# A change to a kernel

A Trainium2 kernel in Tile. Each change is traced through the code before it is run; then its result is given, and at the end why.

## The inputs

From the reference program:

~~~python
D_MODEL = 1024
BATCH = 1
SEQ = 256
DEPTH = 2
HEAD_DIM = 64
H_MLA = 8
H_MOBA = 8
MLA_WIDTH = H_MLA * HEAD_DIM
MOBA_WIDTH = H_MOBA * HEAD_DIM
D_MIX = MLA_WIDTH + MOBA_WIDTH
Q_LORA = 256
KV_LORA = 128
NOPE_DIM = 64
ROPE_DIM = 32
V_DIM = HEAD_DIM
QK_DIM = NOPE_DIM + ROPE_DIM
ROPE_THETA = 10000.0
MOBA_BLOCK = 256
MOBA_TOPK = 3
Q_BLOCK = 128
MOBA_Q_CHUNK = 64
N_BUCKETS = 32
REL_MAX_DIST = 4096
EPS = 1e-6
IN_SPLITS = (Q_LORA, KV_LORA, ROPE_DIM, MLA_WIDTH, MOBA_WIDTH, MOBA_WIDTH, MOBA_WIDTH, MOBA_WIDTH)
IN_OFFSETS = (Q_LORA,
              Q_LORA + KV_LORA,
              Q_LORA + KV_LORA + ROPE_DIM,
              Q_LORA + KV_LORA + ROPE_DIM + MLA_WIDTH,
              Q_LORA + KV_LORA + ROPE_DIM + MLA_WIDTH + MOBA_WIDTH,
              Q_LORA + KV_LORA + ROPE_DIM + MLA_WIDTH + 2 * MOBA_WIDTH,
              Q_LORA + KV_LORA + ROPE_DIM + MLA_WIDTH + 3 * MOBA_WIDTH)
kernel_name = "hybrid_mla_moba_adaln_block"
def setup_inputs(seed: int = 0) -> dict:
    key = jax.random.key(seed)
    ks = jax.random.split(key, 20)
    f32 = jnp.float32
    nrm = lambda k, shape, s: jax.random.normal(k, shape, f32) * s
    return {
        "x": nrm(ks[0], (BATCH, SEQ, D_MODEL), 1.0),
        "c": nrm(ks[1], (BATCH, D_MODEL), 1.0),
        "positions": jnp.broadcast_to(jnp.arange(SEQ, dtype=jnp.int32), (BATCH, SEQ)),
        "norm_g": 1.0 + nrm(ks[2], (DEPTH, D_MODEL), 0.05),
        "w_ada": nrm(ks[3], (DEPTH, D_MODEL, 3 * D_MODEL), 0.5 * D_MODEL ** -0.5),
        "b_ada": nrm(ks[4], (DEPTH, 3 * D_MODEL), 0.01),
        "w_in": nrm(ks[5], (DEPTH, D_MODEL, D_IN), D_MODEL ** -0.5),
        "mla_q_norm_g": 1.0 + nrm(ks[6], (DEPTH, Q_LORA), 0.05),
        "mla_w_uq": nrm(ks[7], (DEPTH, Q_LORA, H_MLA * QK_DIM), Q_LORA ** -0.5),
        "mla_kv_norm_g": 1.0 + nrm(ks[8], (DEPTH, KV_LORA), 0.05),
        "mla_w_ukv": nrm(ks[9], (DEPTH, KV_LORA, H_MLA * (NOPE_DIM + V_DIM)), KV_LORA ** -0.5),
        "mla_q_g": 1.0 + nrm(ks[10], (DEPTH, QK_DIM), 0.05),
        "mla_k_g": 1.0 + nrm(ks[11], (DEPTH, QK_DIM), 0.05),
        "moba_q_g": 1.0 + nrm(ks[12], (DEPTH, HEAD_DIM), 0.05),
        "moba_k_g": 1.0 + nrm(ks[13], (DEPTH, HEAD_DIM), 0.05),
        "w_out": nrm(ks[14], (DEPTH, D_MIX, D_MODEL), D_MIX ** -0.5),
        "rel_bias": nrm(ks[15], (N_BUCKETS, H_MOBA), 0.5),
    }
def setup_inputs(seed=0):
    import zlib
    import numpy as np
    out = dict(_drawn_inputs(seed))
    spreads = {}
    factors = {'norm_g': 7.515,
     'b_ada': 8.0,
     'mla_q_norm_g': 8.0,
     'mla_kv_norm_g': 8.0,
     'mla_q_g': 8.0,
     'mla_k_g': 8.0,
     'moba_q_g': 8.0,
     'moba_k_g': 8.0,
     'rel_bias': 3.187}
    for name, (base, spread) in spreads.items():
        noise = np.random.default_rng([zlib.crc32(name.encode()), seed]).standard_normal(out[name].shape)
        drawn = base * np.exp(spread * noise) if base else spread * noise
        out[name] = __import__('jax').numpy.asarray(drawn.astype(out[name].dtype))
    for name, factor in factors.items():
        out[name] = (out[name] * factor).astype(out[name].dtype)
    return out
~~~

## The kernel

This version passes the check below. Parts that the changes do not touch are left out, as marked.

~~~python
from contextlib import ExitStack
import numpy as np
import concourse.bass as bass
import concourse.tile as tile
from concourse import mybir
from concourse._compat import with_exitstack
from concourse.masks import make_identity
F32 = mybir.dt.float32
F32R = mybir.dt.float32r
I32 = mybir.dt.int32
AF = mybir.ActivationFunctionType
ALU = mybir.AluOpType
AX = mybir.AxisListType
PSUM = bass.MemoryType.PSUM
S = 256
NT = 2
D = 1024
KT = 8
DEPTH = 2
H = 8
HD = 64
QKD = 96
EPS = 1e-6
NEG = -1e38
# ... lines 25 to 109 stand in the diff
    for bits in (8, 19, 30):
        v = np.floor(rest * 2.0 ** bits) / 2.0 ** bits
        parts.append(float(v))
        rest -= v
    parts.append(float(np.float32(rest)))
    for i in range(2):
        V.tensor_scalar(kk[:, i], angf, float(np.float32(1.0 / two_pi)), 0.25 * i, op0=ALU.mult, op1=ALU.add)
        V.tensor_copy(rr[:, i], angf)
    V.tensor_scalar(kk, kk, MAGIC, MAGIC, op0=ALU.add, op1=ALU.subtract)
    V.tensor_scalar(kh, kk, 1.0 / 4096.0, MAGIC, op0=ALU.mult, op1=ALU.add)
    V.tensor_scalar(kh, kh, MAGIC, 4096.0, op0=ALU.subtract, op1=ALU.mult)
    V.tensor_tensor(kl, kk, kh, op=ALU.subtract)
    for v in parts:
        for k in (kh, kl):
            V.scalar_tensor_tensor(rr, k, -v, rr, op0=ALU.mult, op1=ALU.add)
# ... lines 125 to 183 stand in the diff
    def plan(key, src, c0, n):
        pieces.extend((key, a, src, c0, n) for a in range(KT // 2))
    def emit_pieces(upto):
        while emitted[0] < min(upto, len(pieces)):
            key, a, src, c0, n = pieces[emitted[0]]
            nm = f"{key[0]}{key[1]}_{a}"
            raw = wp.tile([128, 2, 512], F32, tag="raw", bufs=RAW, name=f"raw_{nm}")
            hi = wp.tile([128, 2, 512], F32R, tag="whi", bufs=8, name=f"whi_{nm}")
            lo = wp.tile([128, 2, 512], F32R, tag="wlo", bufs=8, name=f"wlo_{nm}")
            nc.sync.dma_start(raw[:, :, 0:n], src[a * 256:(a + 1) * 256, c0:c0 + n]
# ... lines 194 to 198 left out
    def piece(key, a):
        if (key, a) not in halves:
            emit_pieces(next(i for i, p in enumerate(pieces) if p[:2] == (key, a)) + 1)
        i, hi, lo = halves[key, a]
        emit_pieces(i + 1 + AHEAD)
        return hi, lo
    def mm3(o, xh, xl, wh, wl, start, stop):
        T.matmul(o, lhsT=xh, rhs=wh, start=start, stop=False)
        T.matmul(o, lhsT=xh, rhs=wl, start=False, stop=False)
        T.matmul(o, lhsT=xl, rhs=wh, start=False, stop=stop)
# ... lines 209 to 214 stand in the diff
        plan(("bv", l), w_in[l], C_VB, 512)
        for a in range(KT // 2):
            for i in range(2):
                pieces.append(((f"o{i}", l), a, w_out[l], 512 * i, 512))
    ss = [cp.tile([128, 16], F32, name=f"ss{l}") for l in range(DEPTH)]
    gate = [None, None]
# ... lines 221 to 234 stand in the diff
                                  .rearrange("(k p) n -> p k n", p=128))
                for i in range(4):
                    T.matmul(p_[32 * i:32 * i + 32, 0:256], lhsT=crep[:, 4 * a + i], rhs=st[:, i],
# ... lines 238 to 244 stand in the diff
    def ada_ss(l, w, j):
        acc = wp.tile([128, 512], F32, tag="acc", bufs=2, name=f"acc{l}{j}{w}")
        c0 = w * D + j * 512
        for a in range(4):
            st = wp.tile([128, 2, 512], F32, tag="raw", bufs=RAW, name=f"ada_{l}{j}{w}{a}")
            nc.sync.dma_start(st, w_ada[l, a * 256:(a + 1) * 256, c0:c0 + 512]
                              .rearrange("(k p) n -> p k n", p=128))
            for i in range(2):
                k = 2 * a + i
                if k == 0:
                    V.tensor_scalar(acc, st[:, 0], cs[:, 0:1], None, op0=ALU.mult)
# ... lines 256 to 262 stand in the diff
        ss_finish(l, w, 4 * j, p_, 4)
    def ada_gate(l):
        g_ = cp.tile([128, D], F32, tag="gate", bufs=1, name=f"gate{l}")
        gate[l] = g_
        for j in range(2):
            acc = wp.tile([128, 512], F32, tag="acc", bufs=2, name=f"acg{l}{j}")
            c0 = 2 * D + j * 512
            G.memset(acc, 0.0)
            G.dma_start(acc[0:1], b_ada[l:l + 1, c0:c0 + 512])
            for a in range(4):
                st = wp.tile([128, 2, 512], F32, tag="raw", bufs=RAW, name=f"adag_{l}{j}{a}")
                nc.sync.dma_start(st, w_ada[l, a * 256:(a + 1) * 256, c0:c0 + 512]
                                  .rearrange("(k p) n -> p k n", p=128))
                for i in range(2):
# ... lines 277 to 283 stand in the diff
        main = list(main)
        fill = [list(f) for f in fill]
        done = [0] * len(fill)
        for i, step in enumerate(main):
            step()
            for n, f in enumerate(fill):
                while done[n] < len(f) * (i + 1) / len(main):
                    f[done[n]]()
                    done[n] += 1
    def steps(gen, n):
        return [lambda: next(gen, None)] * n
    h_hi = cp.tile([128, KT, S], F32R, name="h_hi")
    h_lo = cp.tile([128, KT, S], F32R, name="h_lo")
    ga_hi = cp.tile([128, 4, S], F32R, name="ga_hi")
    ga_lo = cp.tile([128, 4, S], F32R, name="ga_lo")
    def g_hi(j, t):
        return (ga_hi if j < 4 else h_hi)[:, j, tok(t)]
# ... lines 301 to 365 stand in the diff
        va = sp.tile([128, NT, H, HD], F32, tag="va", bufs=1, name=f"va{l}")
        cT = sp.tile([128, 3, S], F32, tag="cT", bufs=1, name=f"cT{l}")
        kr = sp.tile([128, NT, 32], F32, tag="kr", bufs=1, name=f"kr{l}")
        krq = sp.tile([128, NT], F32, tag="krq", bufs=1, name=f"krq{l}")
        sg = sp.tile([128, KT, S], F32, tag="sg", bufs=1, name=f"sg{l}")
        uq = []
        for k in range(2):
            u_ = sp.tile([128, 768], F32, tag=("bqT", "bkT")[k], bufs=1, name=f"uq{l}{k}")
            nc.sync.dma_start(u_, mla_w_uq[l, k * 128:(k + 1) * 128])
            uq.append(u_)
        ukv = sp.tile([128, 1024], F32, tag="vb", bufs=1, name=f"ukv{l}")
# ... lines 377 to 399 stand in the diff
                V.tensor_tensor(o.rearrange("p h (o f) -> p h o f", o=2),
                                src[:, :, 16 * half:16 * half + 16].unsqueeze(2).to_broadcast([128, nh, 2, 16]),
                                rope[:, i, l, t, half].rearrange("p (o f) -> p o f", o=2).unsqueeze(1)
                                .to_broadcast([128, nh, 2, 16]), op=ALU.mult)
# ... lines 404 to 410 stand in the diff
                             p_[0:QKD].rearrange("p (h t) -> p h t", h=4), AF.Copy,
                             scale=vec[0:QKD, col:col + 1])
        def mla_q(t):
            qn = sp.tile([128, H, QKD], F32, tag="qn", bufs=2, name=f"qn{l}{t}")
            rp = sp.tile([128, H, 32], F32, tag="rp", bufs=1, name=f"rp{l}{t}")
            sq = sp.tile([128, H, QKD], F32, tag="sq", bufs=1, name=f"sq{l}{t}")
            s8 = sp.tile([128, H], F32, tag="s8", bufs=2, name=f"s8{l}{t}")
# ... lines 418 to 508 stand in the diff
                             rhs=PT[:, hh, b], start=(b == 0), stop=(b == nb - 1))
            gf = oT[:, 0:128]
# ... lines 511 to 589 stand in the diff
    for i in range(384):
        d = 255 - i
        b = 32 if d < 0 else d if d < 16 else 16 + int((d >= edges).sum())
        oh[b, i] = 1.0
    return oh
# ... lines 595 to 600 left out
def kernel(**inputs):
# ... lines 602 to 604 left out
    arrays, args = {}, []
    given = [(n, np.ascontiguousarray(inputs[n])) for n in _INS]
    for name, a in given + [("onehot", _onehot()), ("invf", _INVF)]:
        arrays[f"in_{name}_dram"] = a
        args.append(nc.dram_tensor(f"in_{name}_dram", a.shape, mybir.dt.from_np(a.dtype),
                                   kind="ExternalInput").ap())
    args.append(nc.dram_tensor("out_0_dram", (1, S, D), F32, kind="ExternalOutput").ap())
# ... lines 612 to 615 left out
~~~

## The check

Each version is built for the chip and then run in the instruction-level simulator with its race detector on. The run must end, and the outputs must be finite and agree with the reference within bounds. A version can fail by a data race, a semaphore race, a deadlock, NaN or inf, wrong values, a read of memory that it has not written, or a refusal by the build. The simulator fills memory that was never written with NaN and refuses most reads of bytes that still belong to an earlier tile. Tile gives a tile its slot at its first write; tiles of one tag take their slots in the order in which the code first writes them, while other ready work may be reordered; a deadlock over slots is found when the kernel is built.

## Change 1, to the kernel above

~~~diff
--- before.py
+++ after.py
@@ -25,85 +25,87 @@
 MAGIC = 12582912.0
 PI = 3.1415925
 RAW = 4
-AHEAD = 3
+AHEAD = 4
 C_A, W_A = 0, 416
 C_GA, C_QB, C_KB, C_VB, C_GB = 416, 928, 1440, 1952, 2464
-V_NG, V_B, V_QN, V_KN, V_MQ, V_MK, V_BQ, V_BK, N_V = 0, 16, 48, 52, 54, 56, 58, 60, 62
+V_NG, V_B, N_A = 0, 16, 48
+V_QN, V_KN, V_MQ, V_MK, V_BQ, V_BK, N_B = 0, 4, 6, 8, 10, 12, 14
+EXP_SET = "natural_log_exp_and_others"
 @with_exitstack
 def trunk(ctx, tc, x, c, positions, norm_g, w_ada, b_ada, w_in, mla_q_norm_g, mla_w_uq,
           mla_kv_norm_g, mla_w_ukv, mla_q_g, mla_k_g, moba_q_g, moba_k_g, w_out, rel_bias,
           onehot, invf, out):
     nc = tc.nc
     pool = lambda name, bufs, **kw: ctx.enter_context(tc.tile_pool(name=name, bufs=bufs, **kw))
+    ctx.enter_context(tc.manual_schedule())
     cp = pool("cp", 1)
     wp = pool("wp", 1)
     sp = pool("sp", 1)
     pp = pool("pp", 1, space=PSUM)
     dp = pool("dp", 1, space=bass.MemoryType.DRAM)
     V, A, T, G = nc.vector, nc.scalar, nc.tensor, nc.gpsimd
-    def ps(tag, bufs, name, shape=(128, 512)):
-        return pp.tile(list(shape), F32, tag=tag, bufs=bufs, name=name)
-    mm = lambda name: ps("mm", 4, name)
-    tr = lambda name: ps("tr", 4, name)
-    tmp = wp.tile([128, 1024], F32, tag="raw", bufs=RAW, name="tmp")
-    c8 = tmp[0:8, 0:128]
+    def bank(name):
+        return pp.tile([128, 512], F32, tag="ps", bufs=8, name=name)
+    tmp = sp.tile([128, 1024], F32, tag="sg", bufs=1, name="tmp")
+    c8, rows_a, rows_b = tmp[0:8, 0:128], tmp[0:N_A, 128:256], tmp[0:N_B, 256:384]
+    invf_s, pos_f = tmp[:, 384:400], tmp[:, 400:400 + NT]
+    ang = tmp[:, 416:448].rearrange("p (t f) -> p t f", t=NT)
+    grope = tmp[:, 448:448 + 64 * DEPTH].rearrange("p (i l f) -> p i l f", i=2, l=DEPTH)
+    rr, kk, kh, kl, sc = (tmp[:, 576 + 64 * i:640 + 64 * i].rearrange("p (s f) -> p s f", s=2) for i in range(5))
+    pos_i = cp.tile([128, NT], I32, name="pos_i")
+    xs = cp.tile([128, NT, D], F32, name="xs")
     A.dma_start(c8, c[0].rearrange("(k p) -> k p", p=128))
-    xs = cp.tile([128, NT, D], F32, name="xs")
+    A.dma_start(pos_i, positions[0].rearrange("(t p) -> p t", p=128))
+    A.dma_start(invf_s, bass.AP(tensor=invf.tensor, offset=invf.offset, ap=[[0, 128], [1, 16]]))
+    A.dma_start(rows_a[V_NG:V_NG + 16], norm_g.rearrange("l (k p) -> (l k) p", p=128))
+    for l in range(DEPTH):
+        A.dma_start(rows_a[V_B + 16 * l:V_B + 16 * l + 16], b_ada[l, 0:2 * D].rearrange("(k p) -> k p", p=128))
     for t in range(NT):
         nc.sync.dma_start(xs[:, t], x[0, t * 128:(t + 1) * 128, :])
-    pos_i = cp.tile([128, NT], I32, name="pos_i")
-    G.dma_start(pos_i, positions[0].rearrange("(t p) -> p t", p=128))
-    invf_s = tmp[:, 416:432]
-    G.dma_start(invf_s, bass.AP(tensor=invf.tensor, offset=invf.offset, ap=[[0, 128], [1, 16]]))
     ident = cp.tile([128, 128], F32, name="ident")
     make_identity(nc, ident)
-    ones = cp.tile([128, 128], F32, name="ones")
-    G.memset(ones, 1.0)
-    rows = tmp[0:N_V, 128:256]
-    G.memset(rows, 1.0)
-    A.dma_start(rows[V_NG:V_NG + 16], norm_g.rearrange("l (k p) -> (l k) p", p=128))
-    for l in range(DEPTH):
-        A.dma_start(rows[V_B + 16 * l:V_B + 16 * l + 16],
-                    b_ada[l, 0:2 * D].rearrange("(k p) -> k p", p=128))
-    G.dma_start(rows[V_QN:V_QN + 4], mla_q_norm_g.rearrange("l (k p) -> (l k) p", p=128))
-    G.dma_start(rows[V_KN:V_KN + 2], mla_kv_norm_g)
-    G.dma_start(rows[V_MQ:V_MQ + 2, 0:64], mla_q_g[:, 0:64])
-    G.dma_start(rows[V_MK:V_MK + 2, 0:64], mla_k_g[:, 0:64])
-    for a in (0, 64):
-        G.dma_start(rows[V_BQ:V_BQ + 2, a:a + 64], moba_q_g)
-        G.dma_start(rows[V_BK:V_BK + 2, a:a + 64], moba_k_g)
-    grope = tmp[:, 256:256 + 64 * DEPTH].rearrange("p (i l f) -> p i l f", i=2, l=DEPTH)
+    sel = cp.tile([128, 1], F32, name="sel")
+    G.memset(sel, 0.0)
+    for i in range(4):
+        G.memset(sel[32 * i:32 * i + 1], 1.0)
+    eps_s = cp.tile([128, 1], F32, name="eps_s")
+    G.memset(eps_s, EPS)
+    G.memset(rows_b, 1.0)
+    G.dma_start(rows_b[V_QN:V_QN + 4], mla_q_norm_g.rearrange("l (k p) -> (l k) p", p=128))
+    G.dma_start(rows_b[V_KN:V_KN + 2], mla_kv_norm_g)
+    G.dma_start(rows_b[V_MQ:V_MQ + 2, 0:64], mla_q_g[:, 0:64])
+    G.dma_start(rows_b[V_MK:V_MK + 2, 0:64], mla_k_g[:, 0:64])
     for i, g in enumerate((mla_q_g, mla_k_g)):
         for l in range(DEPTH):
             G.dma_start(grope[:, i, l], bass.AP(tensor=g.tensor, offset=g.offset + l * QKD + 64,
                                                 ap=[[0, 128], [1, 32]]))
-    oh_s = wp.tile([33, 384], F32, tag="raw", bufs=RAW, name="oh_s")
-    G.dma_start(oh_s, onehot)
+    for a in (0, 64):
+        G.dma_start(rows_b[V_BQ:V_BQ + 2, a:a + 64], moba_q_g)
+        G.dma_start(rows_b[V_BK:V_BK + 2, a:a + 64], moba_k_g)
+    ones = cp.tile([128, 128], F32, name="ones")
+    G.memset(ones, 1.0)
     rb_s = cp.tile([33, H], F32, name="rb_s")
     G.memset(rb_s, NEG)
     G.dma_start(rb_s[0:32], rel_bias)
-    ct_ps = tr("ct_ps")
+    oh_s = sp.tile([33, 384], F32, tag="PT", bufs=3, name="oh_s")
+    G.dma_start(oh_s, onehot)
+    cmask = cp.tile([128, S], F32, name="cmask")
+    G.memset(cmask, 0.0)
+    G.affine_select(out=cmask, in_=cmask, pattern=[[-1, S]], compare_op=ALU.is_ge, fill=NEG,
+                    base=128, channel_multiplier=1)
+    flip = cp.tile([128, 128], F32, name="flip")
+    G.memset(flip, 0.0)
+    G.affine_select(out=flip, in_=flip, pattern=[[1, 128]], compare_op=ALU.not_equal, fill=1.0,
+                    base=-127, channel_multiplier=1)
+    ct_ps = bank("ct_ps")
     T.transpose(ct_ps[:, 0:8], c8, ident[0:8, 0:8])
     cs = cp.tile([128, KT], F32, name="cs")
     A.activation(cs, ct_ps[:, 0:8], AF.Silu)
     crep = cp.tile([128, KT, 32], F32, name="crep")
     V.tensor_copy(crep, cs.unsqueeze(2).to_broadcast([128, KT, 32]))
-    sel = cp.tile([128, 1], F32, name="sel")
-    G.memset(sel, 0.0)
-    for i in range(4):
-        G.memset(sel[32 * i:32 * i + 1], 1.0)
-    vt_ps = tr("vt_ps")
-    T.transpose(vt_ps[:, 0:N_V], rows, ident[0:N_V, 0:N_V])
-    vec = cp.tile([128, N_V], F32, name="vec")
-    V.tensor_copy(vec, vt_ps[:, 0:N_V])
-    V.tensor_scalar(vec[:, V_MQ:V_MQ + 2], vec[:, V_MQ:V_MQ + 2], QKD ** -0.5, None, op0=ALU.mult)
-    V.tensor_scalar(vec[:, V_BQ:V_BQ + 2], vec[:, V_BQ:V_BQ + 2], HD ** -0.5, None, op0=ALU.mult)
-    pos_f = tmp[:, 432:432 + NT]
     V.tensor_copy(pos_f, pos_i)
-    ang = tmp[:, 384:416].rearrange("p (t f) -> p t f", t=NT)
     V.tensor_tensor(ang, pos_f.unsqueeze(2).to_broadcast([128, NT, 16]),
                     invf_s.unsqueeze(1).to_broadcast([128, NT, 16]), op=ALU.mult)
-    rr, kk, kh, kl, sc = (tmp[:, 448 + 64 * i:512 + 64 * i].rearrange("p (s f) -> p s f", s=2) for i in range(5))
     angf = ang.rearrange("p t f -> p (t f)")
     two_pi = 2.0 * np.pi
     parts, rest = [], two_pi
@@ -125,59 +127,57 @@
     V.tensor_scalar(rr[:, 1], rr[:, 1], float(np.float32(0.5 * np.pi)), None, op0=ALU.add)
     V.tensor_scalar(rr, rr, PI, -PI, op0=ALU.min, op1=ALU.max)
     A.activation(sc, rr, AF.Sin)
-    loaded = [None]
-    def load_exp():
-        loaded[0] = A.preload_act_table_set("natural_log_exp_and_others")
-        tc.keep_in_program_order(loaded[0])
-    def act(*args, **kw):
-        tc.add_manual_dep(A.activation(*args, **kw).ins, loaded[0].ins.name,
-                          mybir.DependencyInfo(mybir.DependencyClass.NoSync, mybir.DependencyReason.DATA),
-                          reason="table")
-    load_exp()
+    A.preload_act_table_set(EXP_SET)
+    vec_a = cp.tile([128, N_A], F32, name="vec_a")
+    vec = cp.tile([128, N_B], F32, name="vec")
+    def columns(dst, src, n):
+        p_ = bank("vec_ps")
+        T.transpose(p_[:, 0:n], src, ident[0:n, 0:n])
+        V.tensor_copy(dst, p_[:, 0:n])
     rope = cp.tile([128, 2, DEPTH, NT, 2, 32], F32, name="rope")
-    sc4 = sc.rearrange("p s (t f) -> p s t f", t=NT)
-    for i in range(2):
-        for l in range(DEPTH):
-            for half, out_half, s, sign in ((0, 0, 1, 1.0), (0, 1, 0, 1.0), (1, 0, 0, -1.0), (1, 1, 1, 1.0)):
-                V.scalar_tensor_tensor(
-                    rope[:, i, l, :, half, 16 * out_half:16 * out_half + 16], sc4[:, s], sign,
-                    grope[:, i, l, 16 * half:16 * half + 16].unsqueeze(1).to_broadcast([128, NT, 16]),
-                    op0=ALU.mult, op1=ALU.mult)
-    cmask = cp.tile([128, S], F32, name="cmask")
-    G.memset(cmask, 0.0)
-    G.affine_select(out=cmask, in_=cmask, pattern=[[-1, S]], compare_op=ALU.is_ge, fill=NEG,
-                    base=128, channel_multiplier=1)
-    e_ps = tr("e_ps")
-    T.matmul(e_ps[0:H, 0:384], lhsT=rb_s, rhs=oh_s, start=True, stop=True)
-    e_sb = wp.tile([H, 384], F32, tag="raw", bufs=RAW, name="e_sb")
-    A.copy(e_sb, e_ps[0:H, 0:384])
+    def rope_tables():
+        columns(vec, rows_b, N_B)
+        V.tensor_scalar(vec[:, V_MQ:V_MQ + 2], vec[:, V_MQ:V_MQ + 2], QKD ** -0.5, None, op0=ALU.mult)
+        V.tensor_scalar(vec[:, V_BQ:V_BQ + 2], vec[:, V_BQ:V_BQ + 2], HD ** -0.5, None, op0=ALU.mult)
+        sc4 = sc.rearrange("p s (t f) -> p s t f", t=NT)
+        for i in range(2):
+            for l in range(DEPTH):
+                for half, out_half, s, sign in ((0, 0, 1, 1.0), (0, 1, 0, 1.0), (1, 0, 0, -1.0), (1, 1, 1, 1.0)):
+                    V.scalar_tensor_tensor(
+                        rope[:, i, l, :, half, 16 * out_half:16 * out_half + 16], sc4[:, s], sign,
+                        grope[:, i, l, 16 * half:16 * half + 16].unsqueeze(1).to_broadcast([128, NT, 16]),
+                        op0=ALU.mult, op1=ALU.mult)
+    bt = cp.tile([128, H, S], F32, name="bt")
     e_d = dp.tile([H, 384], F32, name="e_d")
-    nc.sync.dma_start(e_d, e_sb)
-    flip = tmp[:, 768:896]
-    G.memset(flip, 0.0)
-    G.affine_select(out=flip, in_=flip, pattern=[[1, 128]], compare_op=ALU.not_equal, fill=1.0,
-                    base=-127, channel_multiplier=1)
-    bt = cp.tile([128, H, S], F32, name="bt")
-    for i in range(2):
-        br = wp.tile([128, 4, S], F32, tag="raw", bufs=RAW, name=f"br{i}")
-        nc.sync.dma_start(br, bass.AP(tensor=e_d.tensor, offset=e_d.offset + i * 4 * 384,
-                                      ap=[[1, 128], [384, 4], [1, S]]))
-        for g in range(2):
-            p_ = tr(f"bt{i}{g}")
-            T.matmul(p_, lhsT=flip, rhs=br[:, 2 * g:2 * g + 2].rearrange("p h j -> p (h j)"),
-                     start=True, stop=True)
-            A.copy(bt[:, 4 * i + 2 * g:4 * i + 2 * g + 2], p_.rearrange("p (h j) -> p h j", h=2))
+    def bias_1():
+        e_ps = bank("e_ps")
+        T.matmul(e_ps[0:H, 0:384], lhsT=rb_s, rhs=oh_s, start=True, stop=True)
+        e_sb = sp.tile([H, 384], F32, tag="PT", bufs=3, name="e_sb")
+        A.copy(e_sb, e_ps[0:H, 0:384])
+        A.dma_start(e_d, e_sb)
+        br = []
+        for i in range(4):
+            b_ = sp.tile([128, 2, S], F32, tag="P", bufs=4, name=f"br{i}")
+            A.dma_start(b_, bass.AP(tensor=e_d.tensor, offset=e_d.offset + i * 2 * 384,
+                                    ap=[[1, 128], [384, 2], [1, S]]))
+            br.append(b_)
+        return br
+    def bias_2(br, i):
+        p_ = bank(f"bt{i}")
+        T.matmul(p_, lhsT=flip, rhs=br[i].rearrange("p h j -> p (h j)"), start=True, stop=True)
+        A.copy(bt[:, 2 * i:2 * i + 2], p_.rearrange("p (h j) -> p h j", h=2))
     def rsqrt(r, ssq, n):
         shp = list(r.shape)
-        m = sp.tile(shp, F32, tag="rs_m", bufs=3, name="rs_m")
-        u = sp.tile(shp, F32, tag="rs_u", bufs=3, name="rs_u")
-        V.tensor_scalar(m, ssq, 1.0 / n, EPS, op0=ALU.mult, op1=ALU.add)
-        act(u, m, AF.Ln)
-        act(r, u, AF.Exp, scale=-0.5)
-        V.tensor_tensor(u, r, r, op=ALU.mult)
-        V.tensor_tensor(u, u, m, op=ALU.mult)
-        V.tensor_scalar(u, u, -0.5, 1.5, op0=ALU.mult, op1=ALU.add)
-        V.tensor_tensor(r, r, u, op=ALU.mult)
+        hm = sp.tile(shp, F32, tag="rs_m", bufs=4, name="rs_m")
+        u = sp.tile(shp, F32, tag="rs_u", bufs=4, name="rs_u")
+        A.activation(u, ssq, AF.Ln, scale=1.0 / n, bias=eps_s)
+        A.activation(r, u, AF.Exp, scale=-0.5)
+        V.tensor_scalar(hm, ssq, -0.5 / n, -0.5 * EPS, op0=ALU.mult, op1=ALU.add)
+        def newton():
+            V.tensor_tensor(u, r, r, op=ALU.mult)
+            V.tensor_tensor(u, u, hm, op=ALU.mult)
+            V.scalar_tensor_tensor(r, u, 1.5, r, op0=ALU.add, op1=ALU.mult)
+        return newton
     def bc(ap, n):
         return ap.unsqueeze(len(ap.shape)).to_broadcast(list(ap.shape) + [n])
     pieces, emitted, halves = [], [0], {}
@@ -209,6 +209,8 @@
     for l in range(DEPTH):
         plan(("a", l), w_in[l], C_A, W_A)
         plan(("ga", l), w_in[l], C_GA, 512)
+        if l == 0:
+            pieces[:] = [pieces[4 * (i % 2) + i // 2] for i in range(8)]
         plan(("gb", l), w_in[l], C_GB, 512)
         plan(("bq", l), w_in[l], C_QB, 512)
         plan(("bk", l), w_in[l], C_KB, 512)
@@ -221,14 +223,15 @@
     def ss_finish(l, w, j, p_, n):
         o = ss[l][:, w * 8 + j:w * 8 + j + n]
         b0 = V_B + 16 * l + w * 8 + j
-        V.tensor_tensor(o, p_[:, 0:n], vec[:, b0:b0 + n], op=ALU.add)
+        V.tensor_tensor(o, p_[:, 0:n], vec_a[:, b0:b0 + n], op=ALU.add)
         if w == 1:
-            V.scalar_tensor_tensor(o, o, 1.0, vec[:, V_NG + 8 * l + j:V_NG + 8 * l + j + n],
+            V.scalar_tensor_tensor(o, o, 1.0, vec_a[:, V_NG + 8 * l + j:V_NG + 8 * l + j + n],
                                    op0=ALU.add, op1=ALU.mult)
     def ss_first(j):
+        evs = []
         for w in (1, 0):
             c0 = w * D + j * 256
-            p_ = tr(f"ada0{j}{w}")
+            p_ = bank(f"ada0{j}{w}")
             for a in range(2):
                 st = wp.tile([128, 4, 256], F32, tag="raw", bufs=RAW, name=f"ada0{j}{w}{a}")
                 nc.sync.dma_start(st, w_ada[0, a * 512:(a + 1) * 512, c0:c0 + 256]
@@ -238,7 +241,9 @@
                              start=(a == 0), stop=(a == 1))
             ev = wp.tile([128, 256], F32, tag="acc", bufs=2, name=f"ev{j}{w}")
             A.copy(ev, p_[:, 0:256])
-            q_ = tr(f"adas0{j}{w}")
+            evs.append(ev)
+        for w, ev in zip((1, 0), evs):
+            q_ = bank(f"adas0{j}{w}")
             for b in range(2):
                 T.matmul(q_[:, b:b + 1], lhsT=ev[:, b * 128:(b + 1) * 128], rhs=sel, start=True, stop=True)
             ss_finish(0, w, 2 * j, q_, 2)
@@ -256,7 +261,7 @@
                 else:
                     V.scalar_tensor_tensor(acc, st[:, i], cs[:, k:k + 1], acc, op0=ALU.mult, op1=ALU.add)
             yield
-        p_ = tr(f"adas{l}{j}{w}")
+        p_ = bank(f"adas{l}{j}{w}")
         for b in range(4):
             T.matmul(p_[:, b:b + 1], lhsT=acc[:, b * 128:(b + 1) * 128], rhs=ones[:, 0:1],
                      start=True, stop=True)
@@ -277,7 +282,7 @@
                     k = 2 * a + i
                     V.scalar_tensor_tensor(acc, st[:, i], cs[:, k:k + 1], acc, op0=ALU.mult, op1=ALU.add)
                 yield
-            p_ = tr(f"adag{l}{j}")
+            p_ = bank(f"adag{l}{j}")
             T.matmul(p_, lhsT=ones, rhs=acc, start=True, stop=True)
             A.copy(g_[:, j * 512:(j + 1) * 512], p_)
     def run(main, *fill):
@@ -301,65 +306,68 @@
     def g_lo(j, t):
         return (ga_lo if j < 4 else h_lo)[:, j, tok(t)]
     xrs = []
-    def xr_new(l):
-        xrs[:] = [sp.tile([128, NT, D], F32, tag="qT", bufs=1, name=f"xr{l}")]
     def tok(t):
         return slice(t * 128, (t + 1) * 128)
     def x_norm(l, t):
         ssx = sp.tile([128, 1], F32, tag="ssx", bufs=2, name=f"ssx{l}{t}")
         rx = sp.tile([128, 1], F32, tag="rx", bufs=2, name=f"rx{l}{t}")
         A.activation(xrs[0][:, t], xs[:, t], AF.Square, accum_out=ssx)
-        rsqrt(rx, ssx, D)
+        newton = rsqrt(rx, ssx, D)
+        yield
+        newton()
         V.tensor_scalar(xrs[0][:, t], xs[:, t], rx, None, op0=ALU.mult)
+        yield
     def h_T(l, t, k0, nk):
-        p_ = tr(f"htr{l}{t}{k0}")
+        p_ = bank(f"htr{l}{t}{k0}")
         hf = p_.rearrange("p (k t) -> p k t", k=4)
         for i in range(nk):
-            T.transpose(p_[:, i * 128:(i + 1) * 128], xrs[0][:, t, (k0 + i) * 128:(k0 + i + 1) * 128], ident)
+            T.transpose(hf[:, i], xrs[0][:, t, (k0 + i) * 128:(k0 + i + 1) * 128], ident)
         for i in range(nk):
             k = k0 + i
-            V.tensor_scalar(hf[:, i], hf[:, i], ss[l][:, 8 + k:9 + k],
-                            ss[l][:, k:k + 1], op0=ALU.mult, op1=ALU.add)
+            V.tensor_scalar(hf[:, i], hf[:, i], ss[l][:, 8 + k:9 + k], ss[l][:, k:k + 1],
+                            op0=ALU.mult, op1=ALU.add)
         A.copy(h_hi[:, k0:k0 + nk, tok(t)], hf[:, 0:nk])
         V.tensor_tensor(h_lo[:, k0:k0 + nk, tok(t)], hf[:, 0:nk], h_hi[:, k0:k0 + nk, tok(t)].bitcast(F32),
                         op=ALU.subtract)
-    def proj_steps(key, n, o, ts_=range(NT)):
-        def step(a):
-            hi, lo = piece(key, a)
-            for i in range(2):
-                for t in ts_:
-                    k = 2 * a + i
-                    mm3(o[t][:, 0:n], h_hi[:, k, tok(t)], h_lo[:, k, tok(t)], hi[:, i, 0:n], lo[:, i, 0:n],
-                        k == 0, k == KT - 1)
-        return [lambda a=a: step(a) for a in range(KT // 2)]
-    def gate_steps(key, o):
-        def step(a):
-            hi, lo = piece(key, a)
-            for i in range(2):
-                k = 2 * a + i
-                for j in range(4):
-                    js = slice(j * 128, (j + 1) * 128)
-                    oj = o[j // 2][:, (j % 2) * S:(j % 2 + 1) * S]
-                    T.matmul(oj, lhsT=hi[:, i, js], rhs=h_hi[:, k], start=(k == 0 and j % 2 == 0), stop=False)
-                    T.matmul(oj, lhsT=hi[:, i, js], rhs=h_lo[:, k], start=False, stop=False)
-                    T.matmul(oj, lhsT=lo[:, i, js], rhs=h_hi[:, k], start=False,
-                             stop=(k == KT - 1 and j % 2 == 1))
-        return [lambda a=a: step(a) for a in range(KT // 2)]
+    def proj_units(key, n, o, ts_=range(NT)):
+        def unit(k):
+            hi, lo = piece(key, k // 2)
+            for t in ts_:
+                mm3(o[t][:, 0:n], h_hi[:, k, tok(t)], h_lo[:, k, tok(t)], hi[:, k % 2, 0:n], lo[:, k % 2, 0:n],
+                    k == 0, k == KT - 1)
+        return [lambda k=k: unit(k) for k in range(KT)]
+    def gate_units(key, o):
+        def unit(k):
+            hi, lo = piece(key, k // 2)
+            for j in range(4):
+                js = slice(j * 128, (j + 1) * 128)
+                oj = o[j // 2][:, (j % 2) * S:(j % 2 + 1) * S]
+                T.matmul(oj, lhsT=hi[:, k % 2, js], rhs=h_hi[:, k], start=(k == 0 and j % 2 == 0), stop=False)
+                T.matmul(oj, lhsT=hi[:, k % 2, js], rhs=h_lo[:, k], start=False, stop=False)
+                T.matmul(oj, lhsT=lo[:, k % 2, js], rhs=h_hi[:, k], start=False,
+                         stop=(k == KT - 1 and j % 2 == 1))
+        return [lambda k=k: unit(k) for k in range(KT)]
     def banks(nm, n=2):
-        return [mm(f"{nm}{i}") for i in range(n)]
-    xr_new(0)
-    x_norm(0, 0)
-    x_norm(0, 1)
+        return [bank(f"{nm}{i}") for i in range(n)]
+    columns(vec_a, rows_a, N_A)
+    xrs[:] = [sp.tile([128, NT, D], F32, tag="qT", bufs=1, name="xr0")]
+    xn = [x_norm(0, t) for t in range(NT)]
+    for g in xn:
+        next(g)
+    ss_first(0)
+    for g in xn:
+        next(g)
     za = banks("za0")
     zg = banks("zga0")
-    a_steps, g_steps = proj_steps(("a", 0), W_A, za), gate_steps(("ga", 0), zg)
+    a_units, g_units = proj_units(("a", 0), W_A, za), gate_units(("ga", 0), zg)
     for j in range(4):
-        ss_first(j)
         for t in range(NT):
             h_T(0, t, 2 * j, 2)
-        a_steps[j]()
         if j < 3:
-            g_steps[j]()
+            ss_first(j + 1)
+        for u in (a_units[2 * j], a_units[2 * j + 1]) + ((g_units[2 * j], g_units[2 * j + 1]) if j < 3 else ()):
+            u()
+    rope_tables()
     for l in range(DEPTH):
         qT = sp.tile([QKD, H, S], F32, tag="qT", bufs=1, name=f"qT{l}")
         kT = sp.tile([QKD, H, S], F32, tag="kT", bufs=1, name=f"kT{l}")
@@ -377,23 +385,27 @@
         nc.sync.dma_start(ukv, mla_w_ukv[l])
         def latents(t):
             z = za[t]
-            cn = sp.tile([128, 384], F32, tag="sq", bufs=1, name=f"cn{l}{t}")
+            cn = sp.tile([128, 384], F32, tag="cn", bufs=2, name=f"cn{l}{t}")
             s2 = sp.tile([128, 2], F32, tag="s2", bufs=2, name=f"s2{l}{t}")
             r2 = sp.tile([128, 2], F32, tag="r2", bufs=2, name=f"r2{l}{t}")
             A.activation(cn[:, 0:256], z[:, 0:256], AF.Square, scale=2.0 ** -0.5, accum_out=s2[:, 0:1])
             A.activation(cn[:, 256:384], z[:, 256:384], AF.Square, accum_out=s2[:, 1:2])
+            newton = rsqrt(r2, s2, 128)
             A.copy(kr[:, t], z[:, 384:416])
             A.activation(cn[:, 0:32], z[:, 384:416], AF.Square, accum_out=krq[:, t:t + 1])
-            rsqrt(r2, s2, 128)
+            yield
+            newton()
             V.tensor_scalar(cn[:, 0:256], z[:, 0:256], r2[:, 0:1], None, op0=ALU.mult)
             V.tensor_scalar(cn[:, 256:384], z[:, 256:384], r2[:, 1:2], None, op0=ALU.mult)
-            p_ = tr(f"ctr{l}{t}")
+            yield
+            p_ = bank(f"ctr{l}{t}")
             for k in range(3):
                 T.transpose(p_[:, k * 128:(k + 1) * 128], cn[:, k * 128:(k + 1) * 128], ident)
             for k in range(3):
                 col = V_QN + 2 * l + k if k < 2 else V_KN + l
                 V.tensor_scalar(cT[:, k, tok(t)], p_[:, k * 128:(k + 1) * 128],
                                 vec[:, col:col + 1], None, op0=ALU.mult)
+            yield
         def rope_mul(dst, src, i, t, nh):
             tm = sp.tile([128, H, 32], F32, tag="rtm", bufs=2, name=f"rtm{l}{i}{t}")
             for o, half in ((dst, 0), (tm[:, 0:nh], 1)):
@@ -404,7 +416,7 @@
             V.tensor_tensor(dst, dst, tm[:, 0:nh], op=ALU.add)
         def heads_T(src, dst, t, col):
             for g in range(2):
-                p_ = tr(f"qtr{l}{t}{g}{col}")
+                p_ = bank(f"qtr{l}{t}{g}{col}")
                 for h in range(4):
                     T.transpose(p_[0:QKD, h * 128:(h + 1) * 128], src[:, 4 * g + h], ident)
                 A.activation(dst[:, 4 * g:4 * g + 4, tok(t)],
@@ -418,91 +430,110 @@
             r8 = sp.tile([128, H], F32, tag="r8", bufs=2, name=f"r8{l}{t}")
             q = []
             for g in range(2):
-                o = mm(f"q{l}{t}{g}")
+                o = bank(f"q{l}{t}{g}")
                 for k in range(2):
                     T.matmul(o[:, 0:384], lhsT=cT[:, k, tok(t)], rhs=uq[k][:, g * 384:(g + 1) * 384],
                              start=(k == 0), stop=(k == 1))
                 q.append(o[:, 0:384].rearrange("p (h d) -> p h d", h=4))
                 A.activation(sq[:, 4 * g:4 * g + 4], q[g], AF.Square)
                 rope_mul(rp[:, 4 * g:4 * g + 4], q[g][:, :, 64:96], 0, t, 4)
+            yield
             V.tensor_reduce(s8, sq, axis=AX.X, op=ALU.add)
-            rsqrt(r8, s8, QKD)
+            newton = rsqrt(r8, s8, QKD)
+            yield
+            newton()
             for g in range(2):
                 V.tensor_tensor(qn[:, 4 * g:4 * g + 4, 0:64], q[g][:, :, 0:64], bc(r8[:, 4 * g:4 * g + 4], 64),
                                 op=ALU.mult)
             V.tensor_tensor(qn[:, :, 64:96], rp, bc(r8, 32), op=ALU.mult)
+            yield
             heads_T(qn, qT, t, V_MQ + l)
+            yield
         def mla_kv(t):
             kn = sp.tile([128, H, QKD], F32, tag="qn", bufs=2, name=f"kn{l}{t}")
             krr = sp.tile([128, 1, 32], F32, tag="krr", bufs=2, name=f"krr{l}{t}")
             sq = sp.tile([128, H, 64], F32, tag="sq", bufs=1, name=f"sk{l}{t}")
             s8 = sp.tile([128, H], F32, tag="s8", bufs=2, name=f"s8k{l}{t}")
             r8 = sp.tile([128, H], F32, tag="r8", bufs=2, name=f"r8k{l}{t}")
-            rope_mul(krr, kr[:, t].unsqueeze(1), 1, t, 1)
             kv = []
             for g in range(2):
-                o = mm(f"kv{l}{t}{g}")
+                o = bank(f"kv{l}{t}{g}")
                 T.matmul(o, lhsT=cT[:, 2, tok(t)], rhs=ukv[:, g * 512:(g + 1) * 512], start=True, stop=True)
                 kv.append(o.rearrange("p (h d) -> p h d", h=4))
                 A.activation(sq[:, 4 * g:4 * g + 4], kv[g][:, :, 0:64], AF.Square)
                 A.copy(va[:, t, 4 * g:4 * g + 4], kv[g][:, :, 64:128])
+            rope_mul(krr, kr[:, t].unsqueeze(1), 1, t, 1)
+            yield
             V.tensor_reduce(s8, sq, axis=AX.X, op=ALU.add)
             V.tensor_scalar(s8, s8, krq[:, t:t + 1], None, op0=ALU.add)
-            rsqrt(r8, s8, QKD)
+            newton = rsqrt(r8, s8, QKD)
+            yield
+            newton()
             for g in range(2):
                 V.tensor_tensor(kn[:, 4 * g:4 * g + 4, 0:64], kv[g][:, :, 0:64], bc(r8[:, 4 * g:4 * g + 4], 64),
                                 op=ALU.mult)
             V.tensor_tensor(kn[:, :, 64:96], krr.to_broadcast([128, H, 32]), bc(r8, 32), op=ALU.mult)
+            yield
             heads_T(kn, kT, t, V_MK + l)
+            yield
         def moba_qk(z, dst, t, col):
-            zv = z.rearrange("p (h d) -> p h d", h=H)
+            zv = z[t].rearrange("p (h d) -> p h d", h=H)
             sq = sp.tile([128, H, HD], F32, tag="sq", bufs=1, name=f"sqb{l}{t}{col}")
             s8 = sp.tile([128, H], F32, tag="s8", bufs=2, name=f"s8b{l}{t}{col}")
             r8 = sp.tile([128, H], F32, tag="r8", bufs=2, name=f"r8b{l}{t}{col}")
             bn = sp.tile([128, H, HD], F32, tag="qn", bufs=2, name=f"bn{l}{t}{col}")
             A.activation(sq, zv, AF.Square)
+            yield
             V.tensor_reduce(s8, sq, axis=AX.X, op=ALU.add)
-            rsqrt(r8, s8, HD)
+            newton = rsqrt(r8, s8, HD)
+            yield
+            newton()
             V.tensor_tensor(bn, zv, bc(r8, HD), op=ALU.mult)
-            p_ = tr(f"btr{l}{t}{col}")
+            yield
+            p_ = bank(f"btr{l}{t}{col}")
             bf = bn.rearrange("p h d -> p (h d)")
             for j in range(4):
                 T.transpose(p_[:, j * 128:(j + 1) * 128], bf[:, j * 128:(j + 1) * 128], ident)
             A.activation(dst[:, :, tok(t)], p_.rearrange("p (j t) -> p j t", j=4), AF.Copy,
                          scale=vec[:, col:col + 1])
+            yield
         def attend(t, j):
             nb = t + 1
             nk = 128 * nb
             off = S - nk
             P_ = sp.tile([128, 2, S], F32, tag="P", bufs=4, name=f"P{l}{t}{j}")
-            PT = sp.tile([128, 2, 2, 128], F32, tag="PT", bufs=3, name=f"PT{l}{t}{j}")
-            sm = sp.tile([128, 2, 2], F32, tag="sm", bufs=3, name=f"sm{l}{t}{j}")
-            sps = tr(f"s{l}{t}{j}")
+            sm = sp.tile([128, 2, 2], F32, tag="sm", bufs=4, name=f"sm{l}{t}{j}")
+            sps = bank(f"s{l}{t}{j}")
+            mk = []
             for hh in range(2):
                 so = sps[:, hh * S:hh * S + nk]
                 if j < 4:
                     h = 2 * j + hh
                     T.matmul(so, lhsT=qT[:, h, tok(t)], rhs=kT[:, h, 0:nk], start=True, stop=True)
-                    mk = cmask[:, off:S]
+                    mk.append(cmask[:, off:S])
                 else:
                     ds_ = slice(64 * hh, 64 * hh + 64)
                     T.matmul(so, lhsT=bqT[ds_, j - 4, tok(t)], rhs=bkT[ds_, j - 4, 0:nk], start=True, stop=True)
-                    mk = bt[:, 2 * (j - 4) + hh, off:S]
-                V.tensor_tensor_reduce(out=P_[:, hh, 0:nk], in0=so, in1=mk, scale=-1.0, scalar=3e38,
-                                       op0=ALU.add, op1=ALU.min, accum_out=sm[:, 0, hh:hh + 1])
-                act(P_[:, hh, 0:nk], P_[:, hh, 0:nk], AF.Exp, scale=-1.0,
-                    bias=sm[:, 0, hh:hh + 1], accum_out=sm[:, 1, hh:hh + 1])
+                    mk.append(bt[:, 2 * (j - 4) + hh, off:S])
+            for hh in range(2):
+                V.tensor_tensor_reduce(out=P_[:, hh, 0:nk], in0=sps[:, hh * S:hh * S + nk], in1=mk[hh], scale=-1.0,
+                                       scalar=3e38, op0=ALU.add, op1=ALU.min, accum_out=sm[:, 0, hh:hh + 1])
+                A.activation(P_[:, hh, 0:nk], P_[:, hh, 0:nk], AF.Exp, scale=-1.0,
+                             bias=sm[:, 0, hh:hh + 1], accum_out=sm[:, 1, hh:hh + 1])
+            yield
             V.reciprocal(sm[:, 1], sm[:, 1])
             for hh in range(2):
                 V.tensor_scalar(P_[:, hh, 0:nk], P_[:, hh, 0:nk], sm[:, 1, hh:hh + 1], None, op0=ALU.mult)
-            p_ = tr(f"ptr{l}{t}{j}")
+            PT = sp.tile([128, 2, 2, 128], F32, tag="PT", bufs=3, name=f"PT{l}{t}{j}")
+            p_ = bank(f"ptr{l}{t}{j}")
             pv = p_.rearrange("p (h b t) -> p h b t", h=2, b=2)
             for hh in range(2):
                 for b in range(nb):
                     T.transpose(pv[:, hh, b], P_[:, hh, b * 128:(b + 1) * 128], ident)
             A.copy(PT[:, :, 0:nb], pv[:, :, 0:nb])
+            yield
             vv = va if j < 4 else vb
-            oT = tr(f"oT{l}{t}{j}")
+            oT = bank(f"oT{l}{t}{j}")
             for b in range(nb):
                 for hh in range(2):
                     T.matmul(oT[64 * hh:64 * hh + 64, 0:128], lhsT=vv[:, b, 2 * (j % 4) + hh],
@@ -511,79 +542,109 @@
             V.tensor_tensor(gf, gf, sg[:, j, tok(t)], op=ALU.mult)
             A.copy(g_hi(j, t), gf)
             V.tensor_tensor(g_lo(j, t), gf, g_hi(j, t).bitcast(F32), op=ALU.subtract)
-        def attend_steps(t, js):
-            return [lambda j=j: attend(t, j) for j in js]
-        def out_steps(y, ts_, as_):
-            def step(a, t, i):
+            yield
+        def out_units(y, ts_, as_):
+            def unit(a, t, i):
                 hi, lo = piece((f"o{i}", l), a)
                 for kk in range(2):
                     k = 2 * a + kk
                     mm3(y[t][i], g_hi(k, t), g_lo(k, t), hi[:, kk], lo[:, kk], k == 0, k == KT - 1)
-            return [lambda a=a, t=t, i=i: step(a, t, i) for a in as_ for t in ts_ for i in range(2)]
-        def residual(y, t):
-            for i in range(2):
-                cs_ = slice(512 * i, 512 * i + 512)
-                V.tensor_tensor(y[t][i], y[t][i], gate[l][:, cs_], op=ALU.mult)
-                V.tensor_tensor(xs[:, t, cs_], xs[:, t, cs_], y[t][i], op=ALU.add)
-                if l == DEPTH - 1:
-                    nc.sync.dma_start(out[0, tok(t), cs_], xs[:, t, cs_])
+            return [lambda a=a, t=t, i=i: unit(a, t, i) for t in ts_ for i in range(2) for a in as_]
+        def residual(y, t, i):
+            cs_ = slice(512 * i, 512 * i + 512)
+            V.tensor_tensor(y[t][i], y[t][i], gate[l][:, cs_], op=ALU.mult)
+            V.tensor_tensor(xs[:, t, cs_], xs[:, t, cs_], y[t][i], op=ALU.add)
+            if l == DEPTH - 1:
+                nc.sync.dma_start(out[0, tok(t), cs_], xs[:, t, cs_])
         ada = steps(ada_gate(l), 9)
         if l + 1 < DEPTH:
             for j in range(2):
                 for w in (1, 0):
                     ada = ada + steps(ada_ss(l + 1, w, j), 5)
         n3 = len(ada) // 3
-        prep = [f for t in range(NT) for f in (lambda t=t: latents(t), lambda t=t: mla_q(t), lambda t=t: mla_kv(t))]
         if l == 0:
-            gs = g_steps[3:]
+            gs = g_units[6:]
         else:
             zg = banks(f"zga{l}")
-            gs = gate_steps(("ga", l), zg)
+            gs = gate_units(("ga", l), zg)
         def gates_out(i, z):
             for j in range(2):
                 A.copy(sg[:, 4 * i + 2 * j:4 * i + 2 * j + 2], z[j].rearrange("p (j t) -> p j t", j=2))
         zgb = []
-        def gb_start():
-            zgb.extend(banks(f"zgb{l}"))
-        gs = gs + [lambda: gates_out(0, zg), gb_start] + \
-            [lambda a=a: gate_steps(("gb", l), zgb)[a]() for a in range(4)] + [lambda: gates_out(1, zgb)]
-        run(prep, gs, ada[0:n3])
+        gs = gs + [lambda: (gates_out(0, zg), zgb.extend(banks(f"zgb{l}")), gate_units(("gb", l), zgb)[0]())] + \
+            [lambda k=k: gate_units(("gb", l), zgb)[k]() for k in range(1, KT)]
+        lat = [steps(latents(t), 3) for t in range(NT)]
+        qs = [steps(mla_q(t), 4) for t in range(NT)]
+        ks = [steps(mla_kv(t), 4) for t in range(NT)]
+        chain = [lat[0][0], lat[1][0], lat[0][0], lat[1][0], lat[0][0], lat[1][0]]
+        for t in range(NT):
+            chain += [qs[t][0], qs[t][0], ks[t][0], qs[t][0], ks[t][0], qs[t][0], ks[t][0], ks[t][0]]
+        if l == 0:
+            br = bias_1()
+            chain += [lambda i=i: bias_2(br, i) for i in range(4)]
+        run(chain, gs, ada[0:n3])
+        gates_out(1, zgb)
         A.activation(sg, sg, AF.Silu)
-        load_exp()
+        A.preload_act_table_set(EXP_SET)
         vb = sp.tile([128, NT, H, HD], F32, tag="vb", bufs=1, name=f"vb{l}")
         bqT = sp.tile([128, 4, S], F32, tag="bqT", bufs=1, name=f"bqT{l}")
         bkT = sp.tile([128, 4, S], F32, tag="bkT", bufs=1, name=f"bkT{l}")
-        def moba_steps():
+        def pipeline(ts_js):
+            gens = [steps(attend(t, j), 3) for t, j in ts_js]
+            n = len(gens)
+            return [lambda i=i: [gens[i - d][0]() for d in range(3) if 0 <= i - d < n] for i in range(n + 2)]
+        zb = {}
+        def moba_units():
             r = []
-            for nm, dst, col in (("bq", bqT, V_BQ + l), ("bk", bkT, V_BK + l)):
-                z = []
-                r.append(lambda z=z, nm=nm: z.extend(banks(f"z{nm}{l}")))
-                r += [lambda a=a, z=z, nm=nm: proj_steps((nm, l), 512, z)[a]() for a in range(4)]
-                r += [lambda t=t, z=z, dst=dst, col=col: moba_qk(z[t], dst, t, col) for t in range(NT)]
-            z = []
-            r.append(lambda z=z: z.extend(banks(f"zbv{l}")))
-            r += [lambda a=a, z=z: proj_steps(("bv", l), 512, z)[a]() for a in range(4)]
-            r += [lambda t=t, z=z: A.copy(vb[:, t], z[t].rearrange("p (h d) -> p h d", h=H)) for t in range(NT)]
+            for nm in ("bq", "bk", "bv"):
+                zb[nm] = []
+                r += [lambda k=k, nm=nm: (zb[nm].extend(banks(f"z{nm}{l}")) if k == 0 else None,
+                                          proj_units((nm, l), 512, zb[nm])[k]()) for k in range(KT)]
             return r
-        run(attend_steps(0, range(4)) + attend_steps(1, range(4)), moba_steps(), ada[n3:2 * n3])
+        units = moba_units()
+        pipe = pipeline([(t, j) for t in range(NT) for j in range(4)])
+        prep = []
+        for nm, dst, col in (("bq", bqT, V_BQ + l), ("bk", bkT, V_BK + l)):
+            z = zb[nm]
+            gen = [moba_qk(z, dst, t, col) for t in range(NT)]
+            prep += [lambda g=g: next(g) for _ in range(4) for g in gen]
+        run(units[0:8], pipe[0:3], ada[n3:n3 + n3 // 2])
+        run(units[8:24], pipe[3:], prep, ada[n3 + n3 // 2:2 * n3])
+        for t in range(NT):
+            A.copy(vb[:, t], zb["bv"][t].rearrange("p (h d) -> p h d", h=H))
         y = [banks(f"y{l}{t}") for t in range(NT)]
-        run(attend_steps(0, range(4, 8)), out_steps(y, (0, 1), (0, 1)), ada[2 * n3:])
-        run(attend_steps(1, range(4, 8)), out_steps(y, (0,), (2, 3)))
-        residual(y, 0)
-        if l + 1 < DEPTH:
-            xr_new(l + 1)
-            x_norm(l + 1, 0)
-            h_T(l + 1, 0, 0, 4)
-            h_T(l + 1, 0, 4, 4)
-        run(out_steps(y, (1,), (2, 3)))
-        residual(y, 1)
-        if l + 1 < DEPTH:
-            x_norm(l + 1, 1)
-            za = banks(f"za{l + 1}")
-            run(proj_steps(("a", l + 1), W_A, za, (0,)))
-            h_T(l + 1, 1, 0, 4)
-            h_T(l + 1, 1, 4, 4)
-            run(proj_steps(("a", l + 1), W_A, za, (1,)))
+        pipe = pipeline([(t, j) for t in range(NT) for j in range(4, 8)])
+        run(pipe, out_units(y, (0, 1), (0, 1)), ada[2 * n3:])
+        last = l + 1 == DEPTH
+        u = out_units(y, (0,), (2, 3))
+        run(u[0:2])
+        residual(y, 0, 0)
+        run(u[2:4])
+        residual(y, 0, 1)
+        u = out_units(y, (1,), (2, 3))
+        if last:
+            run(u[0:2])
+            residual(y, 1, 0)
+            run(u[2:4])
+            residual(y, 1, 1)
+            break
+        xrs[:] = [sp.tile([128, NT, D], F32, tag="qT", bufs=1, name=f"xr{l + 1}")]
+        xn = [x_norm(l + 1, t) for t in range(NT)]
+        run(u[0:2])
+        next(xn[0])
+        residual(y, 1, 0)
+        next(xn[0])
+        run(u[2:4])
+        h_T(l + 1, 0, 0, 4)
+        h_T(l + 1, 0, 4, 4)
+        residual(y, 1, 1)
+        za = banks(f"za{l + 1}")
+        next(xn[1])
+        run(proj_units(("a", l + 1), W_A, za, (0,)))
+        next(xn[1])
+        h_T(l + 1, 1, 0, 4)
+        h_T(l + 1, 1, 4, 4)
+        run(proj_units(("a", l + 1), W_A, za, (1,)))
 def _onehot():
     edges = np.array([23, 32, 46, 64, 91, 128, 182])
     oh = np.zeros((33, 384), np.float32)
~~~

### Trace

1. The hunks, in order.
- Constants: `AHEAD` goes 3 to 4, and the constant columns split into `vec_a` (48) and `vec` (14).
- Setup: `tc.manual_schedule()` is entered; tags "mm" and "tr" (4 banks each) become one tag "ps" with 8 banks; `tmp` moves to tag "sg"; `oh_s` and `e_sb` move to "PT", `br` to "P"; `sel`, `eps_s` and `flip` are resident tiles.
- `load_exp` and its manual dependencies become direct table preloads; rope and bias setup become functions.
- `rsqrt` returns a `newton` closure and takes epsilon as a bias tile.
- Piece order: the first eight pieces are interleaved as a, ga, a, ga.
- `ss_first`, `ada_ss`, `ada_gate`: bank names change, and both `ev` tiles are made before their reductions.
- `x_norm` becomes a generator, and the projections become per-k units.
- Latents, q, kv and moba_qk become staged generators; `cn` gets its own tag with 2 slots.
- `attend` has three stages in a software pipeline; `out_units` changes its nesting to `for t in ts_ for i in range(2) for a in as_`; the layer tail is rearranged.

2. Setup overlays of `tmp`. The columns are c8 0–127, rows 128–383, invf 384–399, pos 400–401, ang 416–447, grope 448–575, and five 64-wide areas from 576 to 895. None overlap and all fit in 1024. `rows_a` rows 0–15, 16–31 and 32–47 are each loaded by DMA, so all 48 rows are written. `rows_b` is memset to 1.0 over 14 rows before its partial loads. `rope_tables()` is called before the layer loop makes the `sg` tile, so the last reader of `tmp` comes first.

3. `rsqrt` arithmetic. `hm = -0.5*(ssq/n + EPS)`, then `u = r*r*hm`, then `r = (u + 1.5)*r`. That is the earlier Newton step with the sign folded in. `eps_s` is `[128,1]`, memset before use, and a legal per-partition bias. For latents, the first 256 columns are scaled by `2**-0.5` before the square, so n = 128 suits both sums. The values hold.

4. PSUM in `run(chain, gs, ada[0:n3])`. Could nine banks be needed? Live at the worst are two gate banks, two q banks, two kv banks, one from `heads_T` and one from `adag`: eight. The za banks are last read in the second latents stage, before q starts. `gates_out(0, zg)` is called before `zgb.extend`. Eight is enough. In the MoBA phase, q's banks are read last at prep item 5 and bv's are taken at main step 8. This gives at most four z banks plus a few for attention.

5. Closures over `zb`: `prep` takes `z = zb[nm]` after `moba_units()` has put the lists there, and the lists are filled in place by `extend`. bk prep items 8 to 15 run at main steps 8 to 15, after bk's units at steps 0 to 7. This is sound.

6. Weight pieces, first eight. The map gives source indices 0,4,1,5,2,6,3,7, so a0, ga0, a1, ga1 and so on. `piece(("a",0),0)` is index 0 and emits up to 5. a3 at index 6 emits up to 11, so indices 8, 9 and 10 want the slots of 0, 1 and 2; their last readers are already issued. No conflict here.

7. Weight pieces in the output projection. Tags "whi" and "wlo" have `bufs=8`. Layer 0 has 8 kinds of 4 pieces, so o0 is 24–27, o1 is 28–31, and layer 1's first is 32. The first `out_units(y, (0, 1), (0, 1))` now runs these units:
- u0: t0 i0 a0, piece 24, emits below 29.
- u1: t0 i0 a1, piece 25, emits below 30.
- u2: t0 i1 a0, piece 28, `emit_pieces(28 + 1 + 4)` emits below 33.
- u3: t0 i1 a1, piece 29, emits below 34.
- u4: t1 i0 a0, piece 24 again.

So u2 asks for piece 32 while 24 to 31 are all live. Piece 24 is still to be read by u4, 25 by u5, 26 and 27 by the later `(2, 3)` groups, and 28 to 31 likewise. The count is nine tiles for eight slots.

8. Did the old order have this? It was a, t, i with AHEAD 3. The first use of piece 28 emitted below 32, so exactly eight pieces. Piece 29 at a = 1 emitted 32 after all four a = 0 units had read 24. Later, piece 31 for t0 emitted index 34, which wants the slot of 26 while t1's read of 26 comes later in code. There, however, the scheduler could hold piece 34 back and issue the ready matmuls first. The new version enters `tc.manual_schedule()`, which by its name keeps the written order.

9. Can u4 be issued while piece 32's writes wait, if order is kept only per engine? `run` has 10 main steps and 8 units. Units done after step i are the least count not below 8(i+1)/10: 1, 2, 3, 4, 4, 5. So u2 falls after pipe step 2 and u4 after pipe step 5. Between them lie pipe steps 3, 4 and 5. Each has `V.tensor_scalar(P_...)`, then `T.transpose(pv[:, hh, b], P_...)`, then `A.copy(PT...)`. These transposes precede u4 on the TensorE queue. If VectorE or ScalarE writes `hi` or `lo`, that engine stands at piece 32 waiting for u4's matmul. The attention steps behind it never run. TensorE waits on them before u4. The cycle closes: write of piece 32, attention work, transpose, u4, release of 24, write of piece 32. If `tc.manual_schedule()` keeps the written order on VectorE and ScalarE, nothing on that engine can pass the blocked write.

10. The engine that writes `hi` and `lo` stands in the omitted lines 194–198. If it were GpSimd alone, the direct cycle through VectorE would be missing. Even so, a slot assigned in written order asks for a ninth slot before the last reader of 24 has been placed, which the build reports if that reader stands, directly or through another engine, behind the waiting write. The raw tiles, four slots shared with ada loads, would also back up behind the blocked conversions.

11. Remaining places. The layer tail keeps y at 4 banks and takes za 2 plus transposes, which fits. `xr1` takes the "qT" slot after the last MLA attention has read `qT0`. The P pipeline has four slots and about two live. The `st` tiles in `ss_first` are consumed in order.

12. Weighing: the arithmetic and PSUM counts hold. The first fault met is the slot cycle at u2 of layer 0's output projection, from the new t, i, a nesting with AHEAD 4 under a fixed order. It depends on no timing. The forecast is a deadlock found at build. The remaining doubt is how far the manual schedule fixes the order and which engine the omitted lines use.

Verdict before the run: it deadlocks (chance of passing: 13 in 100).

### Result

The version deadlocked.

~~~text
DeadlockException: Deadlock detected!
Tile ada_1001_1435 (needed by I-1436, InstDMACopy from kernel.py::255) is waiting for a slot of tag 'raw' of pool 'wp' (bufs=4); all of that tag's slots are held by ada_1000_1335, raw_bv0_1_1281, raw_bv0_2_1339, raw_bv0_3_1390.
Tile sqb0110_1276 (needed by I-1280, InstActivation from kernel.py::485) is waiting for a slot of tag 'sq' of pool 'sp' (bufs=1); all of that tag's slots are held by sqb0010_1258.
If the tiles on a line above must be live at the same time, raise bufs= for their tag or give some of them another tag.
  line 673, in kernel: with tile.TileContext(nc) as tc:
~~~

## Trying a fix

Both waits have one root. ScalarE stands at I-1280, the Square into `sqb0110` (layer 0, t=1, col 10), whose only "sq" slot `sqb0010` holds until t=0's `V.tensor_reduce`. The new `prep` order runs both tokens' first stages before either second one. Between them `pipe[4]` puts a `g_lo` subtraction on VectorE that needs `A.copy(g_hi(j, t), gf)`, queued behind I-1280, so the reduction is never reached. The "raw" line follows: `ada_1000` awaits VectorE, the three bv tiles likely a ScalarE conversion. A repair must give each token its own squares; `bn` has two slots and costs no SBUF, which is nearly full. The same slip stands in `out_units`, as step 7 counts: piece 32 is written before piece 24's last reader. Nesting i, a, t mends it.

~~~diff
--- before.py
+++ after.py
@@ -479,11 +479,10 @@
         def moba_qk(z, dst, t, col):
             zv = z[t].rearrange("p (h d) -> p h d", h=H)
-            sq = sp.tile([128, H, HD], F32, tag="sq", bufs=1, name=f"sqb{l}{t}{col}")
             s8 = sp.tile([128, H], F32, tag="s8", bufs=2, name=f"s8b{l}{t}{col}")
             r8 = sp.tile([128, H], F32, tag="r8", bufs=2, name=f"r8b{l}{t}{col}")
             bn = sp.tile([128, H, HD], F32, tag="qn", bufs=2, name=f"bn{l}{t}{col}")
-            A.activation(sq, zv, AF.Square)
-            yield
-            V.tensor_reduce(s8, sq, axis=AX.X, op=ALU.add)
+            A.activation(bn, zv, AF.Square)
+            yield
+            V.tensor_reduce(s8, bn, axis=AX.X, op=ALU.add)
             newton = rsqrt(r8, s8, HD)
             yield
@@ -550,5 +549,5 @@
                     k = 2 * a + kk
                     mm3(y[t][i], g_hi(k, t), g_lo(k, t), hi[:, kk], lo[:, kk], k == 0, k == KT - 1)
-            return [lambda a=a, t=t, i=i: unit(a, t, i) for t in ts_ for i in range(2) for a in as_]
+            return [lambda a=a, t=t, i=i: unit(a, t, i) for i in range(2) for a in as_ for t in ts_]
         def residual(y, t, i):
             cs_ = slice(512 * i, 512 * i + 512)
~~~

The two `bn` tiles fill the two "qn" slots, and both bq tokens finish before bk's first Square. Each `bn` is reduced before its product overwrites it. In the output projection pieces 24 and 25 are spent before 28 asks for 32; pieces 34 and 35 then find four spent, so eight are live at most. With `t` fixed, the later calls keep their order. A wrong value or a further fault hidden by this deadlock remains possible, though the recounted banks and slots fit. Chance of passing: 76 in 100.

The patched version failed with a data race.

~~~text
PsumBankConflict: PSUM bank conflict (core 0): PE WRITE(s004_1632) and the earlier PE WRITE(s004_1632) both use PSUM bank 1, partitions 0-31, and nothing orders them: the earlier instruction is PE instruction #625 and engine PE is only synchronized with PE instructions through #614. PSUM collision: two Tensor Engine matmuls from different row tiles (stationary operands at SBUF partitions 0 and 64, tiling mode 64x128) write the same PSUM bank quadrant (partitions 0-127 and 0-127) without ordering. The PE array runs different row tiles of one tiling mode concurrently; on trn2 this is NRT error 1004 (PSUM_COLLISION) at 4 or more fp32 columns per matmul and silently wrong sums at 1-2 columns. Order the two with a semaphore wait, or put them on different banks. (neuron-cc's scheduler fences such pairs, in a pass concourse does not run; Tile serializes the accesses to each PSUM bank.)
[cut]
~~~

### A second try, on top of the first

The first fault is gone: the build ends, and a race the deadlock hid shows. The message, cut at its end, names `s004`: l=0, t=0, j=4, the first MoBA scores. There `ds_` starts at SBUF partition 0 for hh=0 and 64 for hh=1, two row tiles, while both outputs lie in halves of one `bank`. Before the change, hh=0's `V.tensor_tensor_reduce` stood between the matmuls; the second matmul waited for that read of the same bank. The change split the loop: both matmuls are now adjacent, and Tile gives two TensorE writes queue order only. Each of the two heads can get its own bank, or the interleaving can come back. Separate banks keep the new order. MLA scores all start at partition 0, and `oT` differs only in columns.

~~~diff
--- before.py
+++ after.py
@@ -503,8 +503,8 @@
             P_ = sp.tile([128, 2, S], F32, tag="P", bufs=4, name=f"P{l}{t}{j}")
             sm = sp.tile([128, 2, 2], F32, tag="sm", bufs=4, name=f"sm{l}{t}{j}")
-            sps = bank(f"s{l}{t}{j}")
+            sps = [bank(f"s{l}{t}{j}{hh}") for hh in range(2)]
             mk = []
             for hh in range(2):
-                so = sps[:, hh * S:hh * S + nk]
+                so = sps[hh][:, 0:nk]
                 if j < 4:
                     h = 2 * j + hh
@@ -516,5 +516,5 @@
                     mk.append(bt[:, 2 * (j - 4) + hh, off:S])
             for hh in range(2):
-                V.tensor_tensor_reduce(out=P_[:, hh, 0:nk], in0=sps[:, hh * S:hh * S + nk], in1=mk[hh], scale=-1.0,
+                V.tensor_tensor_reduce(out=P_[:, hh, 0:nk], in0=sps[hh][:, 0:nk], in1=mk[hh], scale=-1.0,
                                        scalar=3e38, op0=ALU.add, op1=ALU.min, accum_out=sm[:, 0, hh:hh + 1])
                 A.activation(P_[:, hh, 0:nk], P_[:, hh, 0:nk], AF.Exp, scale=-1.0,
~~~

Two live score tiles never share a bank, so the two row tiles cannot collide, for either token and every j. A reused bank waits for its earlier readers. The new risk is the bank count: four z or y banks plus two score banks make six of eight, and both score banks are read before that item's `ptr` and `oT` writes. Columns from 0 leave the values alone. Another race, behind the cut or later in the run, is the remaining doubt. Chance of passing: 77 in 100.

The patched version passed the check.

The first patch's run shows the deadlock gone and the last run the race gone, though not on a chip; the two parts of the first patch were not tested apart. Squares of its own for each token were one repair and not the only one: reducing t=0's squares before t=1's Square would break the cycle too. The patch gives up the new `out_units` nesting needlessly and takes a second score bank for MLA too. "Piece 32 is written before piece 24's last reader" is false: `plan`'s successor loop puts `i` inside `a`, so the first eight units use 24 to 27 and emit through 31. The "ScalarE conversion" was guessed from left-out lines.

## Why change 1 failed

Under the order kept by `tc.manual_schedule()`, a tile's slot must be freed by work that does not queue behind the write waiting for it; that follows from the message and the check's slot rule. The old `moba_qk` protected the squares by writing and reducing them in one call.

The second rule is that Tile gives two TensorE accesses to one bank of one tile queue order only, which does not keep two row tiles apart. The old alternating score loop supplied the missing wait.

On a chip. The build stops while the instructions are being ordered, so no program exists and nothing reaches a chip.

The trace in hindsight. The forecast of a deadlock was right, but by a wrong cause: steps 7 to 10 placed the cycle on `whi`/`wlo`.
Step 7, "o0 is 24–27, o1 is 28–31", is false: the planning loop has `for a in range(KT // 2)` outside `for i in range(2)`, so o0 has pieces 24, 26, 28, 30 and o1 has 25, 27, 29, 31. Units u0 to u3 read 24, 26, 25 and 27 and emit through 31, which is eight tiles. Piece 32 is first emitted when piece 28 is used, after u4 has read 24. So no ninth slot is asked for, and step 10's "asks for a ninth slot" is false too. Step 8 rests on the same wrong numbering: in the old order, piece 26 had been read by both t before piece 31 emitted index 34.
Step 12, "The first fault met is the slot cycle at u2", is false: the block came in the earlier MoBA phase. Step 9's cycle starts from the supposed ninth tile, so it does not arise.
Steps 4 and 5 walked the same `prep` list and checked banks and closures, but not tag `sq`. No step asked which row tiles write one bank, so the second fault was missed as well. The patched version keeps eight weight tiles with either nesting.

To carry over. When a function is cut into generator stages that are interleaved under a fixed order, check for every tag, whatever its `bufs`, that the last reader that frees a slot does not queue, on its own engine or through another, behind the write that waits for that slot. When a loop is split, check which wait between two matmuls from different row tiles into one PSUM bank went with it.
